# A change to a kernel

A Trainium2 kernel in Tile for eight cores. Each change is traced through the code before it is run; then its result is given, and at the end why.

## The inputs

From the reference program:

~~~python
D_MODEL = 1024
BATCH = 1
SEQ = 512
DEPTH = 1
D_MIX = D_MODEL
HEAD_DIM = 64
D_POOL = D_MIX // 4
D_CONV = D_MIX // 4
D_NSA = D_MIX // 2
N_POOL_GROUPS = 4
POOL_GROUP = D_POOL // N_POOL_GROUPS
POOL_WINDOWS = (2, 4, 8, 16)
CONV_WIDTH = 3
N_HEADS = D_NSA // HEAD_DIM
N_KV = 2
GROUP = N_HEADS // N_KV
D_KV = N_KV * HEAD_DIM
CMP_BLOCK = 32
CMP_STRIDE = 16
CMP_HIDDEN = 128
SLC_BLOCK = 64
N_SELECT = 16
N_LOCAL = 2
WINDOW = 512
Q_BLOCK = 128
N_BUCKETS = 32
MAX_DISTANCE = 128
ALPHA = (2 * DEPTH) ** 0.25
BETA = (8 * DEPTH) ** -0.25
LN_EPS = 1e-5
NEG = -1e30
FORCED = 1e9
PROJ_SIZES = (D_POOL, D_POOL,
              D_CONV, D_CONV, D_CONV, D_CONV,
              D_NSA, D_KV, D_KV, D_KV, D_KV, D_KV, D_KV, 3 * N_HEADS, D_NSA)
D_PROJ = sum(PROJ_SIZES)
kernel_name = 'hymba_pool_conv_nsa_deepnorm'
_drawn_inputs = setup_float32
def setup_float32(seed: int = 0) -> dict:
    key = jax.random.key(0)
    ks = jax.random.split(key, 16)
    f = jnp.float32
    nrm = lambda k, s: jax.random.normal(k, s, f)
    return {
        'x': nrm(ks[0], (BATCH, SEQ, D_MODEL)),
        'w_in': nrm(ks[1], (DEPTH, D_MODEL, D_PROJ)) * D_MODEL ** -0.5,
        'w_out': nrm(ks[2], (DEPTH, D_MIX, D_MODEL)) * (D_MIX ** -0.5 * BETA),
        'pool_w': nrm(ks[3], (DEPTH, N_POOL_GROUPS, POOL_GROUP, POOL_GROUP)) * POOL_GROUP ** -0.5,
        'pool_scale': 1.0 + 0.1 * nrm(ks[4], (DEPTH, D_POOL)),
        'conv_w': nrm(ks[5], (DEPTH, CONV_WIDTH, D_CONV)) * CONV_WIDTH ** -0.5,
        'cmp_pe_k': 0.1 * nrm(ks[6], (DEPTH, CMP_BLOCK, HEAD_DIM)),
        'cmp_w1_k': nrm(ks[7], (DEPTH, CMP_BLOCK * HEAD_DIM, CMP_HIDDEN)) * (CMP_BLOCK * HEAD_DIM) ** -0.5,
        'cmp_w2_k': nrm(ks[8], (DEPTH, CMP_HIDDEN, HEAD_DIM)) * (2.0 * CMP_HIDDEN ** -0.5),
        'cmp_pe_v': 0.1 * nrm(ks[9], (DEPTH, CMP_BLOCK, HEAD_DIM)),
        'cmp_w1_v': nrm(ks[10], (DEPTH, CMP_BLOCK * HEAD_DIM, CMP_HIDDEN)) * (CMP_BLOCK * HEAD_DIM) ** -0.5,
        'cmp_w2_v': nrm(ks[11], (DEPTH, CMP_HIDDEN, HEAD_DIM)) * (2.0 * CMP_HIDDEN ** -0.5),
        'rel_bias': 0.5 * nrm(ks[12], (N_BUCKETS, N_HEADS)),
        'ln_g': 1.0 + 0.02 * nrm(ks[13], (DEPTH, D_MODEL)),
        'ln_b': 0.02 * nrm(ks[14], (DEPTH, D_MODEL)),
    }
def setup_float32(seed=0):
    import zlib
    import numpy as np
    out = dict(_drawn_inputs(seed))
    spreads = {}
    factors = {'pool_scale': 4.648,
     'cmp_pe_k': 25.372,
     'cmp_pe_v': 5.549,
     'rel_bias': 3.026,
     'ln_g': 7.517,
     'ln_b': 7.879}
    for name, (base, spread) in spreads.items():
        noise = np.random.default_rng([zlib.crc32(name.encode()), seed]).standard_normal(out[name].shape)
        drawn = base * np.exp(spread * noise) if base else spread * noise
        out[name] = __import__('jax').numpy.asarray(drawn.astype(out[name].dtype))
    for name, factor in factors.items():
        out[name] = (out[name] * factor).astype(out[name].dtype)
    return out
def setup_inputs():
    return {k: jnp.asarray(v).astype(jnp.bfloat16) for k, v in setup_float32(0).items()}
~~~

## The kernel

This version passes the check below.

~~~python
import math
import ml_dtypes
import numpy as np
import concourse.bass as bass
from concourse import mybir
from concourse.libnrt import (
    PhysicalAddress,
    get_dma_mask_from_physical,
    logical_to_physical_core_id,
)
BF = mybir.dt.bfloat16
F32 = mybir.dt.float32
ACT = mybir.ActivationFunctionType
ALU = mybir.AluOpType
ALPHA = 2.0 ** 0.25
NEG = -1e30
VLEN = 640 + 992
def input_shard_spec():
    all8 = ("core_a", "core_b", "hbm")
    return {
        "pool_w": (None, ("core_a", "core_b"), None, "hbm"),
        "pool_scale": (None, all8),
        "conv_w": (None, None, all8),
        "rel_bias": (None, all8),
        "cmp_w1_k": (None, ("core_b", "hbm"), None),
        "cmp_w1_v": (None, ("core_b", "hbm"), None),
        "cmp_pe_k": (None, ("core_b", "hbm"), None),
        "cmp_pe_v": (None, ("core_b", "hbm"), None),
    }
def _bucket(n):
    n = max(n, 0)
    if n < 16:
        return n
    v = np.float32(np.log(np.float32(n) / np.float32(16.0)))
    large = 16 + int(np.float32(v / np.float32(math.log(8.0))) * np.float32(16))
    return min(large, 31)
def _onehot():
    oh = np.zeros((33, VLEN), np.float32)
    for i in range(640):
        d = 511 - i
        oh[_bucket(d) if d >= 0 else 32, i] = 1.0
    for i in range(992):
        d = i - 511
        oh[_bucket(d) if d >= 0 else 32, 640 + i] = 1.0
    return oh.astype(ml_dtypes.bfloat16)
class Route:
    def __init__(self, arm, rank):
        logical = arm.logical - arm.logical % 8 + rank
        phys = logical_to_physical_core_id(logical, arm.node_id_4, trn_type="TRN2")
        pa = PhysicalAddress.from_phys(phys)
        self.pnc, self.rid = pa.pnc, pa.rid
        self.mask = get_dma_mask_from_physical(arm.pa.phys, phys)
def _engines(mask, taken, n):
    free = [e for e in range(16) if (mask & ~taken) >> e & 1][:n]
    assert len(free) == n
    return sum(1 << e for e in free)
def _sends(arm, items, n):
    taken, out = 0, []
    for rank, src, dst, sem in items:
        r = Route(arm, rank)
        m = _engines(r.mask, taken, n)
        taken |= m
        out.append(bass.RemoteDMATransfer(
            dma_engine_mask=m, srcs=[src],
            dsts=[bass.Dst(dst, rid=r.rid, pnc=r.pnc, write_sem=sem.sem)],
            alu_op=bass.HOSTGEN_ALU_COPY))
    return out
def kernel(tc, ins, outs):
    nc = tc.nc
    x, w_in, w_out, out = ins["x"][0], ins["w_in"][0], ins["w_out"][0], outs[0][0]
    POOL = [mybir.EngineType.Pool]
    onehot_d = nc.inline_tensor(_onehot(), name="onehot_const")
    p = np.arange(128)
    pair_d = nc.inline_tensor((0.25 * (p[:, None] % 32 == p[None, :] % 32)).astype(np.float32), name="pair_const")
    hi = np.float32(ml_dtypes.bfloat16(ALPHA))
    al = np.zeros((64, 32), np.float32)
    al[np.arange(32), np.arange(32)] = hi
    al[np.arange(32) + 32, np.arange(32)] = np.float32(ALPHA) - hi
    alpha_d = nc.inline_tensor(al.astype(ml_dtypes.bfloat16), name="alpha_const")
    band = np.zeros((8, 128, 3, 128), np.float32)
    for c in range(8):
        w = (2, 4, 8, 16)[c // 2]
        d = p[None, :] - p[:, None]
        inside = (d >= 0) & (d < w)
        eye = (d == 0).astype(np.float32)
        band[c, :, 0] = inside / np.minimum(p + 1, w)[None, :] - eye
        band[c, :, 1] = inside / w - eye
        d = d + 128
        band[c, :, 2] = ((d >= 0) & (d < w)) / w
    band_d = nc.inline_tensor((0.5 * band).astype(ml_dtypes.bfloat16), name="band_const")
    vec_d = nc.dram_tensor("bias_vec", [VLEN], BF)
    w_r = w_in.rearrange("(k p) c -> p k c", p=128)
    with (
        tc.sbuf_pool(name="sb", bufs=1) as sb,
        tc.sbuf_pool(name="wk", bufs=8) as wk,
        tc.psum_pool(name="ps", bufs=1) as ps,
        tc.manual_schedule(),
    ):
        def bank(name, shape=(128, 512), dt=F32, tag="bank", bufs=4):
            return ps.tile(list(shape), dt, name=name, tag=tag, bufs=bufs)
        onehot = sb.tile([33, VLEN], BF, name="onehot")
        relb = sb.tile([33, 1], BF, name="relb")
        pe = sb.tile([8, 128], BF, name="pe")
        xs = [sb.tile([128, 1024], BF, name=f"xs{n}") for n in range(4)]
        w1 = sb.tile([128, 8, 128], BF, name="w1")
        w2 = sb.tile([128, 8, 99], BF, name="w2")
        w3 = sb.tile([128, 8, 128], BF, name="w3")
        w4 = sb.tile([128, 8, 128], BF, name="w4")
        def wload(dst, lo, n, off):
            nc.sync.dma_start(out=dst[:, :, lo:lo + n], in_=w_r[:, :, bass.ds(off, n)])
        def xload(eng, n):
            eng.dma_start(out=xs[n][:], in_=x[n * 128:(n + 1) * 128, :])
        nc.vector.memset(relb[:], NEG)
        xload(nc.scalar, 0)
        nc.scalar.dma_start(out=relb[0:32, :], in_=ins["rel_bias"][:, :])
        nc.scalar.dma_start(out=onehot[:], in_=onehot_d[:, :])
        xload(nc.scalar, 1)
        pid_s = nc.sync.partition_id()
        j = pid_s % 4
        g = pid_s // 4
        nz = (j + 3) // 4
        offa = j * 128 + nz * 128 + g * 64 + 2048
        offb = j * 128 + nz * 256 + g * 64 + 2176
        wload(w1, 0, 64, offa)
        wload(w1, 64, 64, offb)
        xload(nc.sync, 2)
        xload(nc.sync, 3)
        ident = sb.tile([128, 128], BF, name="ident")
        flip = sb.tile([128, 128], BF, name="flip")
        valid = sb.tile([128, 4], F32, name="valid")
        zero = sb.tile([128, 512], BF, name="zero")
        warm = sb.tile([128, 1], F32, name="warm")
        fin = sb.tile([128, 2, 8, 256], BF, name="fin")
        nc.vector.memset(warm[:], 0.0)
        nc.vector.memset(ident[:], 1.0)
        nc.vector.memset(flip[:], 1.0)
        nc.vector.memset(valid[:], 1.0)
        nc.vector.memset(zero[:].bitcast(F32), 0.0)
        nc.gpsimd.dma_start(out=pe[:, 0:64], in_=ins["cmp_pe_k"][0])
        nc.gpsimd.dma_start(out=pe[:, 64:128], in_=ins["cmp_pe_v"][0])
        nc.gpsimd.affine_select(out=ident[:], in_=ident[:], pattern=[[1, 128]], compare_op=ALU.is_equal, fill=0.0, base=0, channel_multiplier=-1)
        nc.gpsimd.affine_select(out=flip[:], in_=flip[:], pattern=[[1, 128]], compare_op=ALU.is_equal, fill=0.0, base=-127, channel_multiplier=1)
        nc.gpsimd.affine_select(out=valid[:], in_=valid[:], pattern=[[128, 4]], compare_op=ALU.is_ge, fill=0.0, base=-31, channel_multiplier=1)
        nc.scalar.activation(warm[:], warm[:], ACT.Exp)
        V = sb.tile([128, 4, 2, 65], BF, name="V")
        nc.gpsimd.memset(V[:, :, :, 64:65], 1.0)
        vc = sb.tile([31, 65], BF, name="vc")
        nc.gpsimd.memset(vc[:, 64:65], 1.0)
        half = sb.tile([128, 1], F32, name="half")
        nc.gpsimd.memset(half[:], -0.5)
        eps = sb.tile([128, 2], F32, name="eps")
        nc.gpsimd.memset(eps[:, 0:1], 0.0)
        nc.gpsimd.memset(eps[:, 1:2], 1e-5)
        u = sb.tile([128, 514], BF, name="u")
        nc.gpsimd.memset(u[64:96, 0:2], 0.0)
        junk = bank("junk", tag="o", bufs=2)
        def idle(n, t=junk):
            for _ in range(n):
                nc.tensor.matmul(t[:], lhsT=zero[:, 0:128], rhs=zero[:], start=True, stop=True)
        kvl = sb.tile([128, 512], BF, name="kvl")
        xT = sb.tile([128, 2, 8, 256], BF, name="xT")
        def xturn(n):
            h, c = n // 2, n % 2 * 128
            pa = bank(f"pxa{n}", (128, 5, 128), BF, tag="pt", bufs=2)
            pb = bank(f"pxb{n}", (128, 3, 128), BF)
            for k in range(8):
                to = pa[:, k, :] if k < 5 else pb[:, k - 5, :]
                nc.tensor.transpose(to, xs[n][:, k * 128:(k + 1) * 128], ident[:])
            nc.vector.tensor_copy(xT[:, h, 0:5, c:c + 128], pa[:])
            nc.scalar.copy(xT[:, h, 5:8, c:c + 128], pb[:])
        def proj(w, m, name, h=None, ks=range(8), p=None, **where):
            if p is None:
                p = bank(name, (128, 512) if h is None else (128, 256), **where)
            for k in ks:
                rhs = xT[:, :, k, :] if h is None else xT[:, h, k, :]
                nc.tensor.matmul(p[0:m, :], lhsT=w[:, k, :], rhs=rhs, start=(k == 0), stop=(k == 7))
            return p
        kT = [sb.tile([128, 256], BF, name=f"kT{h}") for h in range(2)]
        vT = [sb.tile([128, 256], BF, name=f"vT{h}") for h in range(2)]
        kvmine = sb.tile([128, 512], BF, name="kvmine")
        hall = sb.tile([128, 4, 62], F32, name="hall")
        yall = sb.tile([128, 2, 8, 32], BF, name="yall")
        idle(5)
        xturn(0)
        seg = VLEN // 4
        pv = bank("pvec")
        for a in range(4):
            nc.tensor.matmul(pv[a * 32:a * 32 + 32, 0:seg], lhsT=relb[:].to_broadcast([33, 32]), rhs=onehot[:, a * seg:(a + 1) * seg], start=True, stop=True)
        vec = sb.tile([128, seg], BF, name="vec")
        nc.scalar.copy(vec[:], pv[:, 0:seg])
        nc.sync.dma_start(out=vec_d[:].rearrange("(a n) -> a n", a=4), in_=vec[0:128:32, :])
        ppe = bank("ppe", (128, 8), BF)
        nc.tensor.transpose(ppe[:], pe[:], ident[0:8, 0:8])
        nc.vector.tensor_copy(kvl[:, 496:504], ppe[:])
        xturn(1)
        every = [kT[0][:], kT[1][:], vT[0][:], vT[1][:], kvl[:], hall[:], yall[:], fin[:]]
        with tc.collective(replica_groups=[list(range(8))], shared_outs=every, sems=9) as cc:
            sc, ska, skb, sv, sh, sya, syb, sfa, sfb = cc.sems
            def send_kv(h):
                for arm in tc.SwitchCoreId(POOL, n=256):
                    me = arm.logical % 8
                    g0, jj = me - me % 4, me % 4
                    if jj == 3:
                        cc.wait_entry_barrier(synchronizes=every[:5])
                        continue
                    items = []
                    for r in range(4):
                        if jj == 0:
                            lo, hi = (256 * h - 8 * r * h, 256 - 8 * r + 232 * h + 8 * r * h)
                            items.append((g0 + r, kvmine[:, lo + 8 * r:hi + 8 * r], kvl[:, lo:hi], sc))
                        elif jj == 1:
                            items.append((g0 + r, kvmine[:, h * 256:h * 256 + 256], kT[h][:], (ska, skb)[h]))
                        else:
                            items.append((g0 + r, kvmine[:, h * 256:h * 256 + 256], vT[h][:], sv))
                    cc.remote_dma_fused(_sends(arm, items, 4))
            p1 = proj(w1, 128, "p1a", 0)
            nc.scalar.copy(kvmine[:, 0:256], p1[:])
            send_kv(0)
            xturn(2)
            xturn(3)
            p1 = proj(w1, 128, "p1b", 1)
            nc.vector.tensor_copy(kvmine[:, 256:512], p1[:])
            send_kv(1)
            cc.wait_inc(ska, 4, acquire=[kT[0][:]])
            cc.wait_inc(skb, 4, acquire=[kT[1][:]])
            cc.wait_inc(sv, 8, acquire=[vT[0][:], vT[1][:]])
            cc.wait_inc(sc, 8, acquire=[kvl[:]])
            wload(w2, 0, 64, pid_s * 64 + 1536)
            wload(w2, 64, 32, pid_s * 32 + 1024)
            wload(w2, 96, 3, pid_s * 3 + 2816)
            tbr = sb.tile([128, 512], BF, name="tbr")
            tbc = sb.tile([31, 512], BF, name="tbc")
            nc.sync.dma_start(out=tbr[:], in_=bass.AP(vec_d, 0, [[1, 128], [1, 512]]))
            nc.sync.dma_start(out=tbc[:], in_=bass.AP(vec_d, 640, [[16, 31], [1, 512]]))
            wc = sb.tile([128, 8, 128], BF, name="wc")
            nc.sync.dma_start(out=wc[0:64], in_=ins["cmp_w1_k"][0].rearrange("(l d) h -> d l h", d=64))
            nc.sync.dma_start(out=wc[64:128], in_=ins["cmp_w1_v"][0].rearrange("(l d) h -> d l h", d=64))
            gate_a = sb.tile([1, 2], BF, name="gate_a")
            nc.sync.dma_start(out=gate_a[:], in_=kvmine[0:1, 256:258])
            wload(w4, 0, 64, (pid_s // 2) * 64)
            wload(w4, 64, 32, pid_s * 32 + 768)
            wload(w4, 96, 32, pid_s * 32 + 512)
            wload(w3, 0, 64, pid_s * 64 + 2840)
            wload(w3, 64, 32, pid_s * 32 + 256)
            wload(w3, 96, 32, pid_s * 32 + 1280)
            convw = sb.tile([128, 3], BF, name="convw")
            with nc.allow_non_contiguous_dma(reason="96 values"):
                nc.gpsimd.dma_start(out=convw[64:96, :], in_=ins["conv_w"][0].rearrange("k c -> c k"))
            w2c = sb.tile([128, 128], BF, name="w2c")
            nc.gpsimd.dma_start(out=w2c[:, 0:64], in_=ins["cmp_w2_k"][0])
            nc.gpsimd.dma_start(out=w2c[:, 64:128], in_=ins["cmp_w2_v"][0])
            poolw = sb.tile([64, 32], BF, name="poolw")
            nc.gpsimd.dma_start(out=poolw[:], in_=ins["pool_w"][0, 0])
            pscb = sb.tile([64, 32], BF, name="pscb")
            nc.gpsimd.dma_start(out=pscb[:], in_=ins["pool_scale"][:, :].to_broadcast([64, 32]))
            cd = sb.tile([128, 3, 32], BF, name="cd")
            cwf = sb.tile([128, 3], F32, name="cwf")
            nc.gpsimd.tensor_copy(cwf[64:96, :], convw[64:96, :])
            for k in range(3):
                nc.gpsimd.tensor_scalar(cd[64:96, k, :], ident[64:96, 64:96], cwf[64:96, k:k + 1], 4.0, ALU.mult, ALU.mult)
            q2 = sb.tile([99, 512], BF, name="q2")
            qd = sb.tile([128, 512], BF, name="qd")
            tb = sb.tile([128, 512], BF, name="tb")
            p20 = proj(w2, 99, "p20", 0)
            ptb = bank("ptb")
            nc.tensor.matmul(ptb[:], lhsT=flip[:], rhs=tbr[:], start=True, stop=True)
            p21 = proj(w2, 99, "p21", 1, ks=range(4), tag="o", bufs=2)
            nc.scalar.mul(q2[:, 0:256], p20[0:99, :], 0.125)
            nc.vector.tensor_copy(qd[64:128, 0:256], q2[0:64, 0:256])
            nc.vector.tensor_copy(tb[:, 256:512], ptb[:, 256:512])
            gate = sb.tile([128, 4, 3], F32, name="gate")
            S, PT, pTs, os_ = {}, {}, {}, {}
            def qk(i):
                w = (i + 1) * 128
                for b in range(2):
                    r = slice(b * 64, b * 64 + 64)
                    S[i, b] = bank(f"s{i}{b}")
                for lo in range(0, w, 256):
                    n = min(256, w - lo)
                    for b in range(2):
                        r = slice(b * 64, b * 64 + 64)
                        nc.tensor.matmul(S[i, b][:, lo:lo + n], lhsT=(q2, qd)[b][r, i * 128:w], rhs=kT[lo // 256][r, 0:n], start=True, stop=True)
            def softmax_one(i, b):
                w = (i + 1) * 128
                e = wk.tile([128, 512], F32, name="e")
                nm = wk.tile([128, 1], F32, name="nm")
                nc.vector.tensor_tensor_reduce(e[:, 0:w], S[i, b][:, 0:w], tb[:, 384 - i * 128:512], -1.0, 3e38, ALU.add, ALU.min, nm[:])
                PT[i, b] = wk.tile([128, 512], BF, name="pr")
                nc.scalar.activation(PT[i, b][:, 0:w], e[:, 0:w], ACT.Exp, bias=nm[:], scale=-1.0)
            def softmax(i):
                for b in range(2):
                    softmax_one(i, b)
            def transposes(i, tag="pt", bufs=2):
                pts = []
                for b in range(2):
                    pts.append(bank(f"pt{i}{b}", (128, 512), BF, tag=tag, bufs=bufs))
                    for k in range(i + 1):
                        ks = slice(k * 128, (k + 1) * 128)
                        nc.tensor.transpose(pts[b][:, ks], PT[i, b][:, ks], ident[:])
                    pTs[i, b] = wk.tile([128, 512], BF, name=f"pT{b}")
                return pts
            def pcopy(i, pts, b, dve=None):
                w = (i + 1) * 128
                if b == 0 if dve is None else dve:
                    nc.vector.tensor_copy(pTs[i, b][:, 0:w], pts[b][:, 0:w])
                else:
                    nc.scalar.copy(pTs[i, b][:, 0:w], pts[b][:, 0:w])
            def values(i):
                o = os_[i // 2]
                for b in range(2):
                    for k in range(i + 1):
                        nc.tensor.matmul(o[:, i % 2, b + 1, :], lhsT=pTs[i, b][:, k * 128:(k + 1) * 128], rhs=V[:, k, b, :], start=(k == 0), stop=(k == i))
            def values_c(i):
                ch = i // 2
                if ch not in os_:
                    os_[ch] = bank(f"o{ch}", (128, 2, 3, 65), tag="o", bufs=2)
                nc.tensor.matmul(os_[i // 2][:, i % 2, 0, :], lhsT=p1T[:, i * 128:(i + 1) * 128], rhs=vc[:], start=True, stop=True)
            def weights(ch):
                o = os_[ch]
                wgt = wk.tile([128, 2, 3], F32, name="wgt")
                nc.vector.reciprocal(wgt[:], o[:, :, :, 64])
                nc.vector.tensor_tensor(wgt[:], wgt[:], gate[:, 2 * ch:2 * ch + 2, :], ALU.mult)
                return wgt
            def weigh(ch, wgt):
                o = os_[ch]
                on = wk.tile([128, 2, 3, 64], BF, name="on")
                nc.vector.tensor_tensor(on[:], o[:, :, :, 0:64], wgt[:].unsqueeze(3).to_broadcast([128, 2, 3, 64]), ALU.mult)
                return on
            def turn(ch, on):
                oT = bank(f"oT{ch}", (64, 256))
                for i in range(2):
                    for b in range(3):
                        nc.tensor.matmul(oT[:, i * 128:(i + 1) * 128], lhsT=on[:, i, b, :], rhs=ident[:], start=(b == 0), stop=(b == 2))
                return oT
            def merge(ch, oT):
                blk = slice(ch * 256, (ch + 1) * 256)
                nc.vector.scalar_tensor_tensor(yT[0:64, blk], oT[:], 0.25, zs[0:64, blk], ALU.mult, ALU.mult)
            yT = sb.tile([128, 512], BF, name="yT")
            qk(0)
            proj(w2, 99, "p21", 1, ks=range(4, 8), p=p21)
            softmax(0)
            nc.scalar.mul(q2[:, 256:512], p21[0:99, :], 0.125)
            qk(1)
            nc.vector.tensor_copy(tb[:, 0:256], ptb[:, 0:256])
            softmax(1)
            nc.vector.tensor_copy(qd[64:128, 256:512], q2[0:64, 256:512])
            hk = bank("hk", (128, 64))
            hv = bank("hv", (128, 64))
            for l in range(8):
                for h, b in ((hk, 0), (hv, 64)):
                    nc.tensor.matmul(h[:, 0:32], lhsT=wc[b:b + 64, l, :], rhs=kvl[b:b + 64, l:l + 497:16], start=(l == 0), stop=(l == 7))
            part = sb.tile([128, 2, 31], F32, name="part")
            for b, h in enumerate((hk, hv)):
                nc.vector.tensor_scalar(part[:, b, :], h[:, 0:31], h[:, 31:32], None, ALU.add)
            pts = transposes(0)
            pcopy(0, pts, 0, False)
            pcopy(0, pts, 1, False)
            qk(2)
            qk(3)
            p4 = proj(w4, 128, "p4", ks=range(2), tag="o", bufs=2)
            for arm in tc.SwitchCoreId(POOL, n=256):
                me = arm.logical % 8
                g0, jj = me - me % 4, me % 4
                src = part[:].rearrange("p b n -> p (b n)")
                cc.remote_dma_fused(_sends(arm, [(g0 + r, src, hall[:, jj, :], sh) for r in range(4)], 4))
            cc.wait_inc(sh, 16, acquire=[hall[:]])
            nc.gpsimd.tensor_tensor(poolw[:], poolw[:], pscb[:], ALU.mult)
            gate_b = sb.tile([1, 2], F32, name="gate_b")
            nc.sync.dma_start(out=gate_b[:], in_=part[0:1, 0, 0:2])
            bandt = sb.tile([128, 3, 128], BF, name="bandt")
            nc.sync.dma_start(out=bandt[:], in_=band_d[bass.ds(pid_s, 1)].rearrange("a p k t -> p (a k) t"))
            xr = sb.tile([64, 2, 1024], BF, name="xr")
            x_h = x.rearrange("(h t) c -> t h c", h=2)
            for d in range(2):
                nc.sync.dma_start(out=xr[d * 32:d * 32 + 32], in_=x_h[bass.ds(pid_s * 32, 32)])
            wo = sb.tile([128, 8, 1024], BF, name="wo")
            for q in range(4):
                rs = slice(q * 2, q * 2 + 2)
                nc.sync.dma_start(out=wo[0:64, rs], in_=w_out[512 + q * 128:640 + q * 128].rearrange("(r p) c -> p r c", p=64))
                nc.sync.dma_start(out=wo[64:96, rs], in_=w_out[q * 64:q * 64 + 64].rearrange("(r p) c -> p r c", p=32))
                nc.sync.dma_start(out=wo[96:128, rs], in_=w_out[256 + q * 64:320 + q * 64].rearrange("(r p) c -> p r c", p=32))
            gb = sb.tile([128, 2, 256], BF, name="gb")
            for v, name in enumerate(("ln_g", "ln_b")):
                for q in range(4):
                    nc.sync.dma_start(out=gb[q * 32:q * 32 + 32, v, :], in_=ins[name][:, q * 256:(q + 1) * 256].to_broadcast([32, 256]))
            pairt = sb.tile([128, 128], F32, name="pairt")
            nc.gpsimd.dma_start(out=pairt[:], in_=pair_d[:, :])
            alpha = sb.tile([64, 32], BF, name="alpha")
            nc.gpsimd.dma_start(out=alpha[:], in_=alpha_d[:, :])
            softmax(2)
            pvt = bank("pvt", (128, 4, 128), BF, tag="o", bufs=2)
            for k in range(4):
                nc.tensor.transpose(pvt[:, k, :], vT[k // 2][:, k % 2 * 128:k % 2 * 128 + 128], ident[:])
            pt1 = transposes(1)
            softmax_one(3, 0)
            proj(w4, 128, "p4", ks=range(2, 7), p=p4)
            hz = sb.tile([128, 62], F32, name="hz")
            nc.vector.tensor_reduce(hz[:], hall[:].rearrange("p j f -> p f j"), mybir.AxisListType.X, ALU.add)
            ht = sb.tile([128, 62], F32, name="ht")
            nc.scalar.activation(ht[:], hz[:], ACT.Tanh, scale=0.5)
            softmax_one(3, 1)
            pcopy(1, pt1, 1)
            hs = sb.tile([128, 62], BF, name="hs")
            nc.vector.scalar_tensor_tensor(hs[:], ht[:], 1.0, hz[:], ALU.add, ALU.mult)
            nc.vector.tensor_copy(V[:, :, :, 0:64], pvt[:].rearrange("p k (b d) -> p k b d", b=2))
            pcopy(1, pt1, 0)
            pkv = bank("pkv", (128, 288))
            nc.tensor.matmul(pkv[0:64, 0:31], lhsT=w2c[:, 0:64], rhs=hs[:, 0:31], start=True, stop=True)
            nc.tensor.matmul(pkv[0:31, 64:128], lhsT=hs[:, 31:62], rhs=w2c[:, 64:128], start=True, stop=True)
            proj(w4, 128, "p4", ks=range(7, 8), p=p4)
            pv4 = sb.tile([128, 512], BF, name="pv4")
            nc.scalar.copy(pv4[:], p4[:])
            gth = sb.tile([128, 512], BF, name="gth")
            nc.scalar.activation(gth[96:99, :], q2[96:99, :], ACT.Tanh, scale=4.0)
            kcT = sb.tile([64, 31], BF, name="kcT")
            nc.vector.tensor_scalar(kcT[:], pkv[0:64, 0:31], 0.5, None, ALU.mult)
            nc.vector.tensor_scalar(vc[:, 0:64], pkv[0:31, 64:128], 0.5, None, ALU.mult)
            s1 = bank("s1", (128, 4, 32))
            for i in range(4):
                nc.tensor.matmul(s1[:, i, 0:31], lhsT=tbc[:, i * 128:(i + 1) * 128], rhs=flip[0:31, 97:128], start=(i == 0), stop=False)
            for i in range(4):
                nc.tensor.matmul(s1[:, i, 0:31], lhsT=q2[0:64, i * 128:(i + 1) * 128], rhs=kcT[:], start=False, stop=(i == 3))
            pt2 = transposes(2)
            for i in range(4):
                nc.tensor.matmul(pkv[:, 160 + i * 32:192 + i * 32], lhsT=pv4[0:64, i * 128:(i + 1) * 128], rhs=poolw[:], start=True, stop=True)
            for i in range(4):
                nc.tensor.matmul(pkv[:, 128 + i * 4:131 + i * 4], lhsT=gth[96:99, i * 128:(i + 1) * 128], rhs=ident[96:99, 96:99], start=True, stop=True)
            vw = sb.tile([128, 128], BF, name="vw")
            nc.scalar.copy(vw[:], pkv[:, 160:288])
            m1 = sb.tile([128, 4], F32, name="m1")
            nc.vector.tensor_reduce(m1[:], s1[:, :, 0:31], mybir.AxisListType.X, ALU.max)
            e1 = sb.tile([128, 4, 31], F32, name="e1")
            nc.vector.tensor_tensor(e1[:], s1[:, :, 0:31], m1[:].unsqueeze(2).to_broadcast([128, 4, 31]), ALU.subtract)
            pr1 = sb.tile([128, 4, 31], BF, name="pr1")
            nc.scalar.activation(pr1[:], e1[:], ACT.Exp)
            nc.vector.tensor_tensor(u[64:96, 2:514], pv4[64:96, :], q2[64:96, :], ALU.mult)
            p3 = proj(w3, 128, "p3", ks=range(3))
            pcopy(2, pt2, 0)
            pcopy(2, pt2, 1)
            nc.vector.tensor_scalar(gate[:], pkv[:, 128:144].rearrange("p (i c) -> p i c", i=4)[:, :, 0:3], 1.0, None, ALU.add)
            nc.vector.tensor_tensor(gate[:, :, 0], gate[:, :, 0], valid[:], ALU.mult)
            pt3 = transposes(3, "bank", 4)
            pcopy(3, pt3, 0)
            pcopy(3, pt3, 1)
            pp1 = bank("pp1", (31, 512), BF, tag="pt", bufs=2)
            for i in range(4):
                nc.tensor.transpose(pp1[:, i * 128:(i + 1) * 128], pr1[:, i, :], ident[:])
            p1T = sb.tile([31, 512], BF, name="p1T")
            nc.vector.tensor_copy(p1T[:], pp1[:])
            proj(w3, 128, "p3", ks=range(3, 5), p=p3)
            for i in range(4):
                values_c(i)
            values(0)
            values(1)
            proj(w3, 128, "p3", ks=range(5, 8), p=p3)
            zth = sb.tile([128, 512], BF, name="zth")
            nc.scalar.activation(zth[:], p3[:], ACT.Tanh, scale=0.5)
            values(2)
            values(3)
            wgt0 = weights(0)
            on0 = weigh(0, wgt0)
            zs = sb.tile([128, 512], BF, name="zs")
            wgt1 = weights(1)
            nc.vector.scalar_tensor_tensor(zs[:], zth[:], 1.0, p3[:], ALU.add, ALU.mult)
            oT0 = turn(0, on0)
            pp = bank("pp", tag="pt", bufs=2)
            for k in range(3):
                nc.tensor.matmul(pp[96:128, :], lhsT=cd[64:96, k, :], rhs=u[64:96, k:k + 512], start=(k == 0), stop=(k == 2))
            for i in range(4):
                blk = slice(i * 128, (i + 1) * 128)
                nc.tensor.matmul(pp[64:96, blk], lhsT=vw[:, i * 32:i * 32 + 32], rhs=bandt[:, min(i, 1), :], start=True, stop=(i == 0))
                if i:
                    nc.tensor.matmul(pp[64:96, blk], lhsT=vw[:, i * 32 - 32:i * 32], rhs=bandt[:, 2, :], start=False, stop=True)
            merge(0, oT0)
            on1 = weigh(1, wgt1)
            nc.vector.tensor_tensor(zs[96:128, :], pv4[96:128, :], zs[96:128, :], ALU.mult)
            def merge_rest(ch):
                blk = slice(ch * 256, (ch + 1) * 256)
                nc.vector.tensor_tensor(yT[64:128, blk], pp[64:128, blk], zs[64:128, blk], ALU.mult)
            merge_rest(0)
            merge_rest(1)
            oT1 = turn(1, on1)
            pys = []
            for ch in range(2):
                pys.append(bank(f"py{ch}", (128, 256)))
                for q in range(4):
                    nc.tensor.matmul(pys[ch][q * 32:q * 32 + 32, :], lhsT=alpha[:], rhs=xr[:, ch, q * 256:(q + 1) * 256], start=True, stop=False)
            merge(1, oT1)
            for ch, sem in ((0, sya), (1, syb)):
                inc = cc.remote_dma_broadcast_einops(yall[:, ch], yT[:, ch * 256:(ch + 1) * 256].rearrange("p (s f) -> p s f", s=8), remote_sem=sem, rearrange="R p S f -> S p R f")
                cc.wait_inc(sem, inc, acquire=[yall[:, ch]])
            for ch in range(2):
                for r in range(8):
                    for q in range(4):
                        nc.tensor.matmul(pys[ch][q * 32:q * 32 + 32, :], lhsT=yall[:, ch, r, :], rhs=wo[:, r, q * 256:(q + 1) * 256], start=False, stop=(r == 7))
            psts, mus, rstds, bss, rgs = [], [], [], [], []
            def spread(ch):
                bss.append(sb.tile([128, 6], F32, name=f"bs{ch}"))
                nc.vector.bn_stats(bss[ch][:], pys[ch][:])
            def gather(ch):
                st = sb.tile([128, 2], F32, name=f"st{ch}")
                nc.vector.bn_aggr(st[:], bss[ch][:])
                nc.vector.scalar_tensor_tensor(st[:, 1:2], st[:, 0:1], st[:, 0:1], st[:, 1:2], ALU.mult, ALU.add)
                psts.append(bank(f"pst{ch}", (128, 2)))
                nc.tensor.matmul(psts[ch][:], lhsT=pairt[:], rhs=st[:], start=True, stop=True)
            def centre(ch):
                mu = sb.tile([128, 2], F32, name=f"mu{ch}")
                nc.vector.tensor_tensor(mu[:], psts[ch][:], eps[:], ALU.add)
                var = sb.tile([128, 1], F32, name=f"var{ch}")
                nc.vector.scalar_tensor_tensor(var[:], mu[:, 0:1], mu[:, 0:1], mu[:, 1:2], ALU.mult, ALU.subtract, reverse1=True)
                rstds.append(sb.tile([128, 1], F32, name=f"rstd{ch}"))
                nc.gpsimd.tensor_tensor(rstds[ch][:], var[:], half[:], ALU.pow)
                mus.append(mu)
            def shift(ch):
                mu = mus[ch]
                rgs.append(sb.tile([128, 256], F32, name=f"rg{ch}"))
                nc.vector.scalar_tensor_tensor(rgs[ch][:], pys[ch][:], mu[:, 0:1], gb[:, 0, :], ALU.subtract, ALU.mult)
            spread(0)
            gather(0)
            spread(1)
            centre(0)
            gather(1)
            for ch in range(2):
                if ch:
                    centre(1)
                shift(ch)
                rs = fin[:, ch, 0, :]
                nc.vector.scalar_tensor_tensor(rs, rgs[ch][:], rstds[ch][:], gb[:, 1, :], ALU.mult, ALU.add)
                sem = (sfa, sfb)[ch]
                for arm in tc.SwitchCoreId(POOL, n=256):
                    me = arm.logical % 8
                    if me == 0:
                        cc.wait_inc(sem, 56, acquire=[fin[:, ch]])
                    else:
                        cc.remote_dma_fused(_sends(arm, [(0, rs, fin[:, ch, me, :], sem)], 8))
        out_r = out.rearrange("(c r t) (q f) -> c q t r f", c=2, t=32, q=4)
        for arm in tc.SwitchCoreId([mybir.EngineType.SP, mybir.EngineType.Activation], n=256):
            if arm.logical % 8 == 0:
                for ch in range(2):
                    for q in range(4):
                        (nc.sync, nc.scalar)[q % 2].dma_start(out=out_r[ch, q], in_=fin[q * 32:q * 32 + 32, ch])
~~~

## The check

Each version is built for the chip and then run in the instruction-level simulator with its race detector on. The run must end, and the outputs must be finite and agree with the reference within bounds. A version can fail by a data race, a semaphore race, a deadlock, NaN or inf, wrong values, a read of memory that it has not written, or a refusal by the build. The simulator fills memory that was never written with NaN and refuses most reads of bytes that still belong to an earlier tile. Tile gives a tile its slot at its first write; tiles of one tag take their slots in the order in which the code first writes them, while other ready work may be reordered; a deadlock over slots is found when the kernel is built.

## Change 1, to the kernel above

~~~diff
--- before.py
+++ after.py
@@ -240,9 +240,6 @@
             wload(w4, 0, 64, (pid_s // 2) * 64)
             wload(w4, 64, 32, pid_s * 32 + 768)
             wload(w4, 96, 32, pid_s * 32 + 512)
-            wload(w3, 0, 64, pid_s * 64 + 2840)
-            wload(w3, 64, 32, pid_s * 32 + 256)
-            wload(w3, 96, 32, pid_s * 32 + 1280)
             convw = sb.tile([128, 3], BF, name="convw")
             with nc.allow_non_contiguous_dma(reason="96 values"):
                 nc.gpsimd.dma_start(out=convw[64:96, :], in_=ins["conv_w"][0].rearrange("k c -> c k"))
@@ -305,24 +302,28 @@
                     nc.vector.tensor_copy(pTs[i, b][:, 0:w], pts[b][:, 0:w])
                 else:
                     nc.scalar.copy(pTs[i, b][:, 0:w], pts[b][:, 0:w])
+            def oview(ch):
+                return os_[ch][:, 0:390].rearrange("p (i b d) -> p i b d", i=2, b=3)
             def values(i):
-                o = os_[i // 2]
+                o = oview(i // 2)
                 for b in range(2):
                     for k in range(i + 1):
                         nc.tensor.matmul(o[:, i % 2, b + 1, :], lhsT=pTs[i, b][:, k * 128:(k + 1) * 128], rhs=V[:, k, b, :], start=(k == 0), stop=(k == i))
             def values_c(i):
                 ch = i // 2
                 if ch not in os_:
-                    os_[ch] = bank(f"o{ch}", (128, 2, 3, 65), tag="o", bufs=2)
-                nc.tensor.matmul(os_[i // 2][:, i % 2, 0, :], lhsT=p1T[:, i * 128:(i + 1) * 128], rhs=vc[:], start=True, stop=True)
+                    os_[ch] = bank(f"o{ch}", tag="o", bufs=2)
+                nc.tensor.matmul(oview(ch)[:, i % 2, 0, :], lhsT=p1T[:, i * 128:(i + 1) * 128], rhs=vc[:], start=True, stop=True)
             def weights(ch):
-                o = os_[ch]
+                o = oview(ch)
                 wgt = wk.tile([128, 2, 3], F32, name="wgt")
                 nc.vector.reciprocal(wgt[:], o[:, :, :, 64])
+                if ch == 0:
+                    nc.vector.tensor_tensor(gate[:, :, 0], gate[:, :, 0], valid[:], ALU.mult)
                 nc.vector.tensor_tensor(wgt[:], wgt[:], gate[:, 2 * ch:2 * ch + 2, :], ALU.mult)
                 return wgt
             def weigh(ch, wgt):
-                o = os_[ch]
+                o = oview(ch)
                 on = wk.tile([128, 2, 3, 64], BF, name="on")
                 nc.vector.tensor_tensor(on[:], o[:, :, :, 0:64], wgt[:].unsqueeze(3).to_broadcast([128, 2, 3, 64]), ALU.mult)
                 return on
@@ -367,6 +368,9 @@
             nc.gpsimd.tensor_tensor(poolw[:], poolw[:], pscb[:], ALU.mult)
             gate_b = sb.tile([1, 2], F32, name="gate_b")
             nc.sync.dma_start(out=gate_b[:], in_=part[0:1, 0, 0:2])
+            wload(w3, 0, 64, pid_s * 64 + 2840)
+            wload(w3, 64, 32, pid_s * 32 + 256)
+            wload(w3, 96, 32, pid_s * 32 + 1280)
             bandt = sb.tile([128, 3, 128], BF, name="bandt")
             nc.sync.dma_start(out=bandt[:], in_=band_d[bass.ds(pid_s, 1)].rearrange("a p k t -> p (a k) t"))
             xr = sb.tile([64, 2, 1024], BF, name="xr")
@@ -393,7 +397,7 @@
                 nc.tensor.transpose(pvt[:, k, :], vT[k // 2][:, k % 2 * 128:k % 2 * 128 + 128], ident[:])
             pt1 = transposes(1)
             softmax_one(3, 0)
-            proj(w4, 128, "p4", ks=range(2, 7), p=p4)
+            proj(w4, 128, "p4", ks=range(2, 6), p=p4)
             hz = sb.tile([128, 62], F32, name="hz")
             nc.vector.tensor_reduce(hz[:], hall[:].rearrange("p j f -> p f j"), mybir.AxisListType.X, ALU.add)
             ht = sb.tile([128, 62], F32, name="ht")
@@ -404,14 +408,12 @@
             nc.vector.scalar_tensor_tensor(hs[:], ht[:], 1.0, hz[:], ALU.add, ALU.mult)
             nc.vector.tensor_copy(V[:, :, :, 0:64], pvt[:].rearrange("p k (b d) -> p k b d", b=2))
             pcopy(1, pt1, 0)
-            pkv = bank("pkv", (128, 288))
+            pkv = bank("pkv", (128, 256))
             nc.tensor.matmul(pkv[0:64, 0:31], lhsT=w2c[:, 0:64], rhs=hs[:, 0:31], start=True, stop=True)
             nc.tensor.matmul(pkv[0:31, 64:128], lhsT=hs[:, 31:62], rhs=w2c[:, 64:128], start=True, stop=True)
-            proj(w4, 128, "p4", ks=range(7, 8), p=p4)
+            proj(w4, 128, "p4", ks=range(6, 8), p=p4)
             pv4 = sb.tile([128, 512], BF, name="pv4")
             nc.scalar.copy(pv4[:], p4[:])
-            gth = sb.tile([128, 512], BF, name="gth")
-            nc.scalar.activation(gth[96:99, :], q2[96:99, :], ACT.Tanh, scale=4.0)
             kcT = sb.tile([64, 31], BF, name="kcT")
             nc.vector.tensor_scalar(kcT[:], pkv[0:64, 0:31], 0.5, None, ALU.mult)
             nc.vector.tensor_scalar(vc[:, 0:64], pkv[0:31, 64:128], 0.5, None, ALU.mult)
@@ -422,23 +424,19 @@
                 nc.tensor.matmul(s1[:, i, 0:31], lhsT=q2[0:64, i * 128:(i + 1) * 128], rhs=kcT[:], start=False, stop=(i == 3))
             pt2 = transposes(2)
             for i in range(4):
-                nc.tensor.matmul(pkv[:, 160 + i * 32:192 + i * 32], lhsT=pv4[0:64, i * 128:(i + 1) * 128], rhs=poolw[:], start=True, stop=True)
-            for i in range(4):
-                nc.tensor.matmul(pkv[:, 128 + i * 4:131 + i * 4], lhsT=gth[96:99, i * 128:(i + 1) * 128], rhs=ident[96:99, 96:99], start=True, stop=True)
-            vw = sb.tile([128, 128], BF, name="vw")
-            nc.scalar.copy(vw[:], pkv[:, 160:288])
+                nc.tensor.matmul(pkv[:, 128 + i * 32:160 + i * 32], lhsT=pv4[0:64, i * 128:(i + 1) * 128], rhs=poolw[:], start=True, stop=True)
             m1 = sb.tile([128, 4], F32, name="m1")
             nc.vector.tensor_reduce(m1[:], s1[:, :, 0:31], mybir.AxisListType.X, ALU.max)
             e1 = sb.tile([128, 4, 31], F32, name="e1")
             nc.vector.tensor_tensor(e1[:], s1[:, :, 0:31], m1[:].unsqueeze(2).to_broadcast([128, 4, 31]), ALU.subtract)
             pr1 = sb.tile([128, 4, 31], BF, name="pr1")
             nc.scalar.activation(pr1[:], e1[:], ACT.Exp)
-            nc.vector.tensor_tensor(u[64:96, 2:514], pv4[64:96, :], q2[64:96, :], ALU.mult)
-            p3 = proj(w3, 128, "p3", ks=range(3))
+            vw = sb.tile([128, 128], BF, name="vw")
+            nc.scalar.copy(vw[:], pkv[:, 128:256])
             pcopy(2, pt2, 0)
             pcopy(2, pt2, 1)
-            nc.vector.tensor_scalar(gate[:], pkv[:, 128:144].rearrange("p (i c) -> p i c", i=4)[:, :, 0:3], 1.0, None, ALU.add)
-            nc.vector.tensor_tensor(gate[:, :, 0], gate[:, :, 0], valid[:], ALU.mult)
+            nc.vector.tensor_tensor(u[64:96, 2:514], pv4[64:96, :], q2[64:96, :], ALU.mult)
+            p3 = proj(w3, 128, "p3", ks=range(2))
             pt3 = transposes(3, "bank", 4)
             pcopy(3, pt3, 0)
             pcopy(3, pt3, 1)
@@ -447,11 +445,18 @@
                 nc.tensor.transpose(pp1[:, i * 128:(i + 1) * 128], pr1[:, i, :], ident[:])
             p1T = sb.tile([31, 512], BF, name="p1T")
             nc.vector.tensor_copy(p1T[:], pp1[:])
-            proj(w3, 128, "p3", ks=range(3, 5), p=p3)
+            gth = sb.tile([128, 512], BF, name="gth")
+            nc.scalar.activation(gth[96:99, :], q2[96:99, :], ACT.Tanh, scale=4.0)
+            proj(w3, 128, "p3", ks=range(2, 5), p=p3)
+            os_[0] = bank("o0", (128, 512), tag="o", bufs=2)
+            pg = os_[0][:, 400:416].rearrange("p (i c) -> p i c", i=4)[:, :, 0:3]
+            for i in range(4):
+                nc.tensor.matmul(pg[:, i, :], lhsT=gth[96:99, i * 128:(i + 1) * 128], rhs=ident[96:99, 96:99], start=True, stop=True)
             for i in range(4):
                 values_c(i)
             values(0)
             values(1)
+            nc.vector.tensor_scalar(gate[:], pg, 1.0, None, ALU.add)
             proj(w3, 128, "p3", ks=range(5, 8), p=p3)
             zth = sb.tile([128, 512], BF, name="zth")
             nc.scalar.activation(zth[:], p3[:], ACT.Tanh, scale=0.5)
~~~

### Trace

1. The hunks in order.
 - Three `wload(w3, ...)` calls leave their place behind the `w4` loads on the sync queue.
 - `oview` is new. `o0` and `o1` become [128,512] tiles of tag "o", viewed as 2x3x65 over columns 0:390.
 - The `valid` multiply moves into `weights(0)`.
 - The `w3` loads come back after `gate_b`.
 - `p4` splits as 0-1, 2-5, 6-7.
 - `pkv` shrinks to 256 columns, with the pool products at 128:256.
 - `gth` moves to just before the values phase, and `vw` moves after `pr1`.
 - `u` and the first part of `p3` move, and `p3` splits as 0-1, 2-4, 5-7.
 - The gate transposes now write `os_[0][:, 400:416]`, and `gate` is formed after `values(1)`.

2. Do the moved `w3` loads reach their first read? The columns written are 0:64, 64:96 and 96:128, which is all 128. The first read is `p3 = proj(w3, 128, "p3", ks=range(2))`, later in the code, under the same tile name. Tile adds the wait on each DMA. The `gate_b` ahead of them reads `part`, which DVE forms from `hk` and `hv`, and neither needs `w3`. No cycle forms; the cost is only time.

3. Is the view the right size? 2 x 3 x 65 = 390. The last `values` output (i%2=1, b+1=2) covers columns 325 to 389. The gate area is 400 to 415, and its last used block is 412 to 414. The tile is 512 x 4 = 2048 bytes, one bank. No columns overlap, and `[:, :, :, 64]` still selects the denominators, giving [128,2,3].

4. Do the accumulation bits survive in `o0`? Each gate matmul is `start=True, stop=True` and finishes its group. Each `values` group runs k=0..i without another group opening inside it. The Trainium skill's PSUM page says a first-matmul flag clears bits over the bank but not data, so finished gate columns keep their numbers. The sums are right if the writes land in order.

5. Is `pkv` still addressed in bounds? For i=0 the output is 128:160, for i=1 160:192, for i=3 224:256. `vw` reads 128:256, and the kv products sit at 0:31 and 64:128. The reads for `kcT` and `vc` remain, and the bank dependency holds PE off during them. `vw` is written before `pp` reads it.

6. Does the split of `p4` and `p3` lose or repeat a k? `p4` takes 0,1; 2,3,4,5; 6,7. `p3` takes 0,1; 2,3,4; 5,6,7. The start is at k=0 and the stop at k=7, each once. No other tile shares their banks while they live, so the open groups are not cleared.

7. Does tag "o" (2 slots) lock? First writes run `junk`, `p21`, `p4`, `pvt`, `o0`, `o1`. `o0` needs `p4` or `pvt` gone, and the only reader of `p4` is the `pv4` copy, earlier on ACT. `o1` needs both gone, and `pvt` is read by the copy into `V`, earlier on DVE. `os_[0]` is already in the dictionary when `values_c(0)` runs, so only `o1` is created there. This closes.

8. Does tag "bank" (4 slots) lock? Around the change the order is `pkv`, `s1`, `p3`, `pt30`, `pt31`. The fifth needs `s1` or `pkv` released. `s1` is last read by `e1`, and `pkv` by `vw` on ACT. `vw` waits for pool products already issued ahead of `pt3` on PE. Neither reader depends on `pt31`. Tag "pt" is released by `pcopy(2, ...)` before `pp1`. No cycle.

9. Is `gate` written before every read? `nc.vector.tensor_scalar(gate[:], pg, 1.0, None, ALU.add)` writes all [128,4,3] before `weights(0)`. There `gate[:, :, 0]` is multiplied by `valid` once, because of `if ch == 0`. `weights(1)` follows and sees the masked values. One PSUM input and an fp32 result are legal on DVE. `gth[96:99]` is written by ACT before PE reads it.

10. Does DVE's read of the gate columns meet PE in one bank? `pg` belongs to `o0`, as do `values_c(0)`, `values_c(1)`, `values(0)` and `values(1)`. The read follows these in code, and Tile serializes two engines in one bank. Later PE work goes to `p3` and `o1`. This pair is ordered.

11. What orders PE against PE inside `o0`? The neighbours are now:
 `lhsT=gth[96:99, i * 128:(i + 1) * 128], rhs=ident[96:99, 96:99]`, K=3 starting at partition 96, hence row tile 96 of height 32;
 then `lhsT=p1T[:, i * 128:(i + 1) * 128], rhs=vc[:]`, K=31 starting at partition 0, hence row tile 0 of height 32.
Both have M=128 and write all four quadrants. Trips 0 to 3 of the gate loop stay on row tile 96. After trip 3 the next PE instruction is `values_c(0)`, 65 columns, same bank, from row tile 0. Disjoint columns (412:415 against 0:65) do not separate them, since the hazard goes by bank and quadrant.

12. Can something between them close it? The PE waits for `values_c(0)` are on `p1T` and `vc`, both produced on DVE without reading the gate result. `p1T` is issued before the gate matmuls and needs nothing of `gth`. There is no `proj` between the two loops. The PSUM page says writes from different row tiles of one tiling mode into one bank and quadrant raise the collision, and that software must synchronise them. Queue order does not close this pair.

13. Was the same pair present before? The gate formerly wrote `pkv` after `pv4[0:64, ...]`, K=64: row tile 0 of height 64, a different tiling mode from the gate's height 32. No height-32 tile at row 0 followed it in that bank. The old neighbours therefore do not test the new pair. The separate `hk` and `hv` banks, and the separate `S[i, b]` banks in `qk`, keep rows 0 and 64 apart in the other tiled code.

14. Weighing. Addressing, slots, accumulation and operand rules close. The one open place is the last gate matmul against `values_c(0)` in the `o0` bank, on row tiles 96 and 0 of one mode, with no wait between. The forecast is a PSUM bank conflict reported as a data race. The doubt is whether the detector follows row tiles of PE; if it takes PE as one ordered queue, the version should pass.

Verdict before the run: it fails with a data race (chance of passing: 46 in 100).

### Result

The version failed with a data race.

~~~text
concourse.bass_interp.WorkerRaceCondition: Worker process crashed during simulation: 1 (exit code 1), 2 (exit code 1), 3 (exit code 1), 5 (exit code 1), 6 (exit code 1), 7 (exit code 1), 8 (exit code 1)
Worker 1 raised bass_rust.PsumBankConflict: PSUM bank conflict (core 0): PE WRITE(o0_1317) and the earlier PE WRITE(o0_1317) both use PSUM bank 1, partitions 0-31, and nothing orders them: the earlier instruction is PE instruction #324 and engine PE is only synchronized with PE instructions through #310. PSUM collision: two Tensor Engine matmuls from different row tiles (stationary operands at SBUF partitions 96 and 0, tiling mode 32x128) write the same PSUM bank quadrant (partitions 0-127 and 0-127) without ordering. The PE array runs different row tiles of one tiling mode concurrently; on tr [cut]
Prior Instruction I-1321 :  PE Matmult out=[dt.float32@o0_1317_set+412:[[512, 128], [1, 3]]] in=[dt.bfloat16@ident_127_set+12384:[[128, 3], [1, 3]], dt.bfloat16@gth_1312_set+49536:[[512, 3], [1, 128]]] start_tensor_calc=True stop_tensor_calc=True tile_size=(32, 128) tile_position=(96, 0) ldweights=False  layer=timed_kernel
Current Instruction I-1322 :  PE Matmult out=[dt.float32@o0_1317_set:[[512, 128], [1, 65]]] in=[dt.bfloat16@vc_146_set:[[65, 31], [1, 65]], dt.bfloat16@p1T_1310_set:[[512, 31], [1, 128]]] start_tensor_calc=True stop_tensor_calc=True tile_size=(32, 128) tile_position=(0, 0) ldweights=False  layer=timed_kernel
Prior Instruction Traceback:
File "kernel.py", line 454, in kernel
nc.tensor.matmul(pg[:, i, :], lhsT=gth[96:99, i * 128:(i + 1) * 128], rhs=ident[96:99, 96:99], start=True, stop=True)
~~~

## Trying a fix

Steps 11 and 12 found it: I-1321 (PE #324, `o0` column 412, row tile 96) is trip 3's gate matmul, I-1322 (row tile 0) `values_c(0)`, both 32x128; PE is synchronized only through #310. The message is cut. A repair needs a cross-engine wait between them.

~~~diff
--- before.py
+++ after.py
@@ -453,9 +453,9 @@
             for i in range(4):
                 nc.tensor.matmul(pg[:, i, :], lhsT=gth[96:99, i * 128:(i + 1) * 128], rhs=ident[96:99, 96:99], start=True, stop=True)
+            nc.vector.tensor_scalar(gate[:], pg, 1.0, None, ALU.add)
             for i in range(4):
                 values_c(i)
             values(0)
             values(1)
-            nc.vector.tensor_scalar(gate[:], pg, 1.0, None, ALU.add)
             proj(w3, 128, "p3", ks=range(5, 8), p=p3)
             zth = sb.tile([128, 512], BF, name="zth")
~~~

The DVE read of `pg` now waits for all four gate matmuls, and `values_c(0)`, writing the same bank, waits for that read. This orders row tile 96 before row tile 0 through DVE. The read needs only `gth` and `ident` through PE, so no cycle appears, and no tile or slot is added. `gate` is still complete before `weights(0)`. The remaining risk is a missing dependency between disjoint columns or a later fault hidden by the stop; both look small. Chance of passing: 90 in 100.

The patched version passed the check.

The pass confirms that the race is gone and that no slot or value fault stood behind it; the patched version was not run on a chip. It cures the fault with a real wait. `values_c(0)` now waits for the gate read on DVE. "A repair needs a cross-engine wait" is too strong: gate columns in a bank that no other 32-row tile writes would also do.

## Why change 1 failed

The deciding rule is on the PSUM page of the Trainium skill: different row tiles of one tiling mode must not write one bank and quadrant unsynchronized. In the original kernel the gate shared `pkv` only with K=64 and K=128 products, so no second 32-row tile met it.

A chip may be harmed too: the page records error 1004 at four or more fp32 columns and silently wrong sums at one or two. This exact 3-against-65-column pair is not among them.

The trace in hindsight. Steps 11 and 12 decided it, and both hold but for one detail of step 12: column 64 of `vc` is written by `nc.gpsimd.memset(vc[:, 64:65], 1.0)` and not on DVE, but that write does not read the gate result either. The result settles the doubt in step 14: the detector does follow row tiles and does not treat PE as one ordered queue. Step 13's distinction between heights 64 and 32 agrees with the passing kernel. The slot closings in steps 7 and 8 are borne out by the build, which finds slot deadlocks and let the failing version reach the simulator. The failing run stopped at the conflict and said nothing of values; the patched version, which keeps the view, the columns and the splits of steps 3 to 6, ran to the end with values within bounds. Step 9 still holds with the gate read moved up, since it stays ahead of `weights(0)`.

To carry over. When a small matmul is moved into another tile's PSUM bank, compare the start partition and K of its stationary operand, and its M, with those of its new PE neighbours in that bank; two different row tiles of one tiling mode that write a common quadrant of the bank need a wait or an explicit drain between them, even at disjoint columns.
